# A change to a kernel

A Trainium2 kernel in Tile for eight cores. Each change is traced through the code before it is run; then its result is given, and at the end why.

## The inputs

From the reference program:

~~~python
D_MODEL = 1024
BATCH = 1
SEQ = 1024
DEPTH = 1
D_MIX = D_MODEL
D_HYENA = D_MIX // 2
D_ATTN = D_MIX - D_HYENA
HEAD_DIM = 64
N_Q_HEADS = D_ATTN // HEAD_DIM
N_KV_HEADS = N_Q_HEADS // 4
GQA_GROUP = N_Q_HEADS // N_KV_HEADS
WINDOW = 128
BLOCK = 128
ROPE_THETA = 10000.0
HYENA_ORDER = 2
SHORT_CONV = 3
FILTER_EMB = 33
FILTER_HIDDEN = 64
N_DIRS = 2
DECAY_TARGET = 1e-2
FAST_DECAY_PCT = 0.3
SLOW_DECAY_PCT = 1.5
EPS = 1e-6
N_HY_PROJ = (HYENA_ORDER + 1) * D_HYENA
D_KV = N_KV_HEADS * HEAD_DIM
D_IN = N_HY_PROJ + D_HYENA + D_ATTN + 2 * D_KV + D_ATTN
kernel_name = "hymba_hyena_swa_hybrid_encoder"
F32 = jnp.float32
_drawn_inputs = setup_float32
def setup_float32(seed: int = 0) -> dict:
    key = jax.random.key(0)
    ks = jax.random.split(key, 24)
    nrm = lambda k, shape, s: jax.random.normal(k, shape, F32) * s
    return {
        'x': nrm(ks[0], (BATCH, SEQ, D_MODEL), 1.0),
        'norm_g': 1.0 + nrm(ks[1], (DEPTH, D_MODEL), 0.02),
        'w_in': nrm(ks[2], (DEPTH, D_MODEL, D_IN), D_MODEL ** -0.5),
        'conv_w': nrm(ks[3], (DEPTH, SHORT_CONV, N_HY_PROJ), SHORT_CONV ** -0.5),
        'conv_b': nrm(ks[4], (DEPTH, N_HY_PROJ), 0.01),
        'filt_w1': nrm(ks[5], (DEPTH, FILTER_EMB, FILTER_HIDDEN), FILTER_EMB ** -0.5),
        'filt_b1': nrm(ks[6], (DEPTH, FILTER_HIDDEN), 0.1),
        'filt_w2': nrm(ks[7], (DEPTH, FILTER_HIDDEN, FILTER_HIDDEN), FILTER_HIDDEN ** -0.5),
        'filt_b2': nrm(ks[8], (DEPTH, FILTER_HIDDEN), 0.1),
        'filt_w3': nrm(ks[9], (DEPTH, FILTER_HIDDEN, FILTER_HIDDEN), FILTER_HIDDEN ** -0.5),
        'filt_b3': nrm(ks[10], (DEPTH, FILTER_HIDDEN), 0.1),
        'filt_w4': nrm(ks[11], (DEPTH, FILTER_HIDDEN, HYENA_ORDER * N_DIRS * D_HYENA), FILTER_HIDDEN ** -0.5),
        'filt_sin_freq': 1.0 + nrm(ks[12], (DEPTH, FILTER_HIDDEN), 0.02),
        'hyena_bias': nrm(ks[13], (DEPTH, HYENA_ORDER, D_HYENA), 1.0),
        'q_norm_g': 1.0 + nrm(ks[14], (DEPTH, HEAD_DIM), 0.02),
        'k_norm_g': 1.0 + nrm(ks[15], (DEPTH, HEAD_DIM), 0.02),
        'attn_sink': nrm(ks[16], (DEPTH, N_Q_HEADS), 0.5),
        'hy_out_norm_g': 1.0 + nrm(ks[17], (DEPTH, D_HYENA), 0.02),
        'attn_out_norm_g': 1.0 + nrm(ks[18], (DEPTH, D_ATTN), 0.02),
        'w_out': nrm(ks[19], (DEPTH, D_MIX, D_MODEL), D_MIX ** -0.5),
    }
def setup_float32(seed=0):
    import zlib
    import numpy as np
    out = dict(_drawn_inputs(seed))
    spreads = {}
    factors = {'filt_sin_freq': 4.912,
     'q_norm_g': 8.0,
     'k_norm_g': 8.0,
     'attn_sink': 8.0,
     'hy_out_norm_g': 35.867,
     'attn_out_norm_g': 34.316,
     'conv_b': 4.243}
    for name, (base, spread) in spreads.items():
        noise = np.random.default_rng([zlib.crc32(name.encode()), seed]).standard_normal(out[name].shape)
        drawn = base * np.exp(spread * noise) if base else spread * noise
        out[name] = __import__('jax').numpy.asarray(drawn.astype(out[name].dtype))
    for name, factor in factors.items():
        out[name] = (out[name] * factor).astype(out[name].dtype)
    return out
def setup_inputs():
    return {k: jnp.asarray(v).astype(jnp.bfloat16) for k, v in setup_float32(0).items()}
~~~

## The kernel

This version passes the check below.

~~~python
import math
import numpy as np
import ml_dtypes
import concourse.bass as bass
from concourse import mybir
from concourse.libnrt import PhysicalAddress, logical_to_physical_core_id, get_dma_mask_from_physical
BF = mybir.dt.bfloat16
F32 = mybir.dt.float32
ALU = mybir.AluOpType
ACTF = mybir.ActivationFunctionType
AX = mybir.AxisListType
NEG = -1.0e30
MAGIC = 12582912.0
EPS = 1e-6
def input_shard_spec():
    eight = ("core_a", "core_b", "hbm")
    return {
        "hyena_bias": (None, None, eight),
        "attn_sink": (None, eight),
        "hy_out_norm_g": (None, eight),
        "attn_out_norm_g": (None, eight),
    }
def _tables():
    bf = ml_dtypes.bfloat16
    n = np.arange(512)
    half = np.pi * np.outer(2 * n + 1, 2 * n + 1) / 2048.0
    cs = np.stack([np.cos(half), np.sin(half)])
    cs = cs.reshape(2, 4, 128, 512).transpose(2, 0, 1, 3)
    full = np.pi * np.outer(n, 2 * n + 1) / 1024.0
    ck = np.stack([np.cos(full), np.sin(full)])
    ck = ck.reshape(2, 4, 128, 512).transpose(2, 0, 1, 3)
    L = 1024
    t = np.linspace(0.0, 1.0, L)
    bands = 16
    f = np.linspace(1e-4, bands - 1, bands)
    w = 2.0 * np.pi * np.arange(L) / L
    z = np.concatenate([t[:, None], np.cos(w[:, None] * f), -np.sin(w[:, None] * f)], axis=1)
    zt = np.zeros((128, 512))
    zt[0:33] = z[:512].T
    zt[64:97] = z[512:].T
    lo = math.log(1e-2) / 1.5
    hi = math.log(1e-2) / 0.3
    delta = np.abs(np.linspace(lo, hi, 512))
    tt = np.arange(512)
    def dec(idx):
        return np.exp(-np.outer(idx / 1023.0, delta))
    d_f = dec(tt)
    d_b = d_f.copy()
    d_b[0] = 0.0
    d_2 = dec(512 + tt)
    d_3 = dec(512 - tt)
    d_3[0] = 0.0
    dd = np.stack([d_f, d_b, d_2, d_3])
    dd = dd.reshape(4, 4, 128, 8, 64).transpose(3, 2, 1, 0, 4)
    pos = np.arange(1024)
    inv = 10000.0 ** (-np.arange(32) / 32.0)
    ang = pos[:, None] * inv[None, :]
    rope = np.stack([np.cos(ang), np.sin(ang)], axis=1).reshape(8, 128, 2, 32).transpose(1, 0, 2, 3)
    m = np.arange(128)
    ident = np.eye(128)
    sd = (m[:, None] == m[None, :] - 1).astype(float)
    su = (m[:, None] == m[None, :] + 1).astype(float)
    ed = np.zeros((128, 128))
    ed[127, 0] = 1.0
    eu = np.zeros((128, 128))
    eu[0, 127] = 1.0
    edge = ed + eu
    edge[64, :] = 1.0
    one0 = np.zeros((128, 128))
    one0[0, :] = 1.0
    ml = np.where(m[None, :] >= m[:, None], 0.0, NEG)
    mr = np.where(m[None, :] <= m[:, None], 0.0, NEG)
    mats = np.stack([ident, sd, su, edge, ml, 0 * ident, mr, one0], axis=1)
    return dict(
        cs=np.ascontiguousarray(cs).astype(bf),
        ck=np.ascontiguousarray(ck).astype(bf),
        zt=np.ascontiguousarray(zt).astype(np.float32),
        dd=np.ascontiguousarray(dd).astype(bf),
        rope=np.ascontiguousarray(rope).astype(np.float32),
        mats=np.ascontiguousarray(mats).astype(bf),
    )
def _peers(arm, count=8):
    me = arm.logical % 8
    base = arm.logical - me
    for d in range(count):
        r = (me + d) % 8
        ph = logical_to_physical_core_id(base + r, arm.node_id_4)
        pa = PhysicalAddress.from_phys(ph, node_id=arm.node_id_4)
        full = get_dma_mask_from_physical(int(arm) % 128, ph)
        yield d, r, pa, [e for e in range(16) if full >> e & 1]
def kernel(tc, ins, outs):
    nc = tc.nc
    Pool = mybir.EngineType.Pool
    tb = {k: nc.inline_tensor(v, name=f"tab_{k}") for k, v in _tables().items()}
    out = outs[0][0]
    x = ins["x"][0]
    w_in = ins["w_in"][0]
    V, S, G, T = nc.vector, nc.scalar, nc.gpsimd, nc.tensor
    ds = bass.ds
    pid = nc.sync.partition_id()
    kvo = (pid // 4) * 64
    off = pid * 64
    with tc.sbuf_pool(name="sb", bufs=1) as sb, tc.sbuf_pool(name="wk", bufs=2) as wk, \
            tc.psum_pool(name="ps", bufs=2) as psp:
        def bank(tag, name="ps"):
            return psp.tile([128, 512], F32, name=name + tag, tag=tag)
        def tbank(name="tp"):
            return psp.tile([128, 8, 128], BF, name=name, tag="t")
        recvH = sb.tile([128, 4, 128], BF, name="recvH")
        recvA = sb.tile([128, 4, 128], BF, name="recvA")
        rsH = sb.tile([128, 8], F32, name="rsH")
        rsA = sb.tile([128, 8], F32, name="rsA")
        big = sb.tile([128, 8, 1024], BF, name="big")
        shared = [recvH[:], recvA[:], rsH[:], rsA[:], big[:]]
        mats = sb.tile([128, 8, 128], BF, name="mats")
        xs = sb.tile([128, 8, 1024], BF, name="xs", tag="xs")
        wA = sb.tile([128, 8, 192], BF, name="wA")
        wB = sb.tile([128, 8, 320], BF, name="wB")
        zt = sb.tile([128, 512], F32, name="zt")
        mw = sb.tile([64, 3, 64], BF, name="mw")
        mv = sb.tile([128, 4], BF, name="mv")
        mwf = sb.tile([128, 3, 128], F32, name="mwf")
        nhalf = sb.tile([128, 16], F32, name="nhalf")
        eb = sb.tile([128, 8, 3, 64], BF, name="eb")
        V.memset(eb[:], 0.0)
        V.memset(mwf[:], 0.0)
        V.memset(nhalf[:], -0.5)
        zeros = sb.tile([128, 512], BF, name="zeros")
        V.memset(zeros[:], 0.0)
        w3 = w_in.rearrange("(k p) n -> p k n", p=128)
        x8 = x.rearrange("(i p) n -> p i n", p=128)
        def tile_load(name, shape, src, dt=BF, eng=None):
            t = sb.tile(shape, dt, name=name)
            (eng or nc.sync).dma_start(out=t[:], in_=src)
            return t
        for i in range(4):
            nc.sync.dma_start(out=xs[:, i], in_=x8[:, i])
        nc.scalar.dma_start(out=mats[:, 0], in_=tb["mats"][:, 0])
        dsin = sb.tile([128, 8], F32, name="dsin")
        S.activation(dsin[:], zeros[:, 0:8], ACTF.Sin)
        nc.scalar.dma_start(out=zt[:], in_=tb["zt"][:])
        ngr = sb.tile([8, 128], BF, name="ngr")
        nc.scalar.dma_start(out=ngr[:], in_=ins["norm_g"][0].rearrange("(k p) -> k p", p=128))
        def vec2(q, nm):
            G.dma_start(out=mv[:, q:q + 1], in_=ins[nm][0].rearrange("(a p o) -> a p o", a=1, o=1).broadcast_to([2, 64, 1]))
        vec2(1, "filt_sin_freq")
        vec2(0, "filt_b1")
        G.dma_start(out=mw[0:33, 0, :], in_=ins["filt_w1"][0])
        G.dma_start(out=mw[0:64, 1, :], in_=ins["filt_w2"][0])
        vec2(2, "filt_b2")
        G.dma_start(out=mw[0:64, 2, :], in_=ins["filt_w3"][0])
        vec2(3, "filt_b3")
        for g in range(3):
            nc.sync.dma_start(out=wA[:, :, g * 64:(g + 1) * 64], in_=w3[:, :, ds(off + 512 * g, 64)])
        for i in range(4, 6):
            nc.sync.dma_start(out=xs[:, i], in_=x8[:, i])
        cw = tile_load("cw", [128, 3, 3, 64], ins["conv_w"][0].rearrange("j (g c) -> j g c", g=3)[:, :, ds(off, 64)].partition_broadcast(128))
        for i in range(6, 8):
            nc.sync.dma_start(out=xs[:, i], in_=x8[:, i])
        nc.sync.dma_start(out=mats[:, 1:4], in_=tb["mats"][:, 1:4])
        cbr = sb.tile([128, 3, 64], BF, name="cbr")
        nc.sync.dma_start(out=cbr[64:65], in_=ins["conv_b"][0].rearrange("(a g c) -> a g c", a=1, g=3)[:, :, ds(off, 64)])
        w4 = sb.tile([128, 4, 64], BF, name="w4")
        w4src = ins["filt_w4"][0].rearrange("m (o c) -> m o c", o=4)[:, :, ds(off, 64)]
        nc.sync.dma_start(out=w4[0:64], in_=w4src)
        nc.sync.dma_start(out=w4[64:128], in_=w4src)
        ddt = sb.tile([128, 4, 4, 64], BF, name="ddt")
        nc.sync.dma_start(out=ddt[:], in_=tb["dd"].rearrange("r p a b c -> r p (a b c)")[ds(pid, 1)].rearrange("r p (a b c) -> (r p) a b c", a=4, b=4))
        for g, o in enumerate((2688 + kvo, 2048 + off, 2560 + kvo, 1536 + off, 2816 + off)):
            nc.sync.dma_start(out=wB[:, :, g * 64:(g + 1) * 64], in_=w3[:, :, ds(o, 64)])
        tK = tile_load("tK", [128, 2, 4, 512], tb["ck"][:])
        hbias = tile_load("hbias", [128, 2, 64], ins["hyena_bias"][0].partition_broadcast(128))
        qkg = sb.tile([128, 2, 64], BF, name="qkg")
        nc.sync.dma_start(out=qkg[:, 0, :], in_=ins["q_norm_g"][0].partition_broadcast(128))
        nc.sync.dma_start(out=qkg[:, 1, :], in_=ins["k_norm_g"][0].partition_broadcast(128))
        rope = tile_load("rope", [128, 8, 2, 32], tb["rope"][:], F32)
        tC = tile_load("tC", [128, 2, 4, 512], tb["cs"][:])
        nc.sync.dma_start(out=mats[:, 4:8], in_=tb["mats"][:, 4:8])
        sink_b = tile_load("sink_b", [128, 1], ins["attn_sink"][0].partition_broadcast(128))
        gain = sb.tile([128, 2, 64], BF, name="gain")
        nc.sync.dma_start(out=gain[:, 0, :], in_=ins["hy_out_norm_g"][0].partition_broadcast(128))
        nc.sync.dma_start(out=gain[:, 1, :], in_=ins["attn_out_norm_g"][0].partition_broadcast(128))
        xres = tile_load("xres", [128, 1024], x[ds(pid * 128, 128), :])
        ident = mats[:, 0, :]
        def pw5(ap):
            G.tensor_tensor(ap, ap, nhalf[:, 0:ap.shape[-1]], op=ALU.pow)
        with tc.collective(replica_groups=[list(range(8))], shared_outs=shared, sems=8) as cc:
            semA, semH, semL, semL2, semG = cc.sems[0], cc.sems[1], cc.sems[2], cc.sems[3], cc.sems[4:8]
            mvf = sb.tile([128, 8], F32, name="mvf")
            def mlp_const(layer):
                if layer == 0:
                    V.tensor_scalar(mvf[:, 4:5], mv[:, 1:2], 1.0 / (2 * math.pi), None, op0=ALU.mult)
                q = (0, 2, 3)[layer]
                V.tensor_scalar(mvf[:, 5 + layer:6 + layer], mv[:, q:q + 1], mvf[:, 4:5], None, op0=ALU.mult)
                n = 33 if layer == 0 else 64
                G.tensor_copy(mwf[0:n, layer, 0:64], mw[0:n, layer])
                G.tensor_copy(mwf[64:64 + n, layer, 64:128], mw[0:n, layer])
            hT = sb.tile([128, 520], BF, name="hT")
            V.memset(hT[:, 512:520], 0.0)
            def mlp(layer, hcur):
                mlp_const(layer)
                ps = bank("c")
                T.matmul(ps[:], mwf[:, layer, :], hcur[:], start=True, stop=True)
                uu = wk.tile([128, 512], F32, name="uu", bufs=1)
                V.tensor_scalar(uu[:], ps[:], mvf[:, 4:5], mvf[:, 5 + layer:6 + layer], op0=ALU.mult, op1=ALU.add)
                rr = wk.tile([128, 512], F32, name="rr", bufs=1)
                V.tensor_scalar(rr[:], uu[:], MAGIC, MAGIC, op0=ALU.add, op1=ALU.subtract)
                V.tensor_tensor(uu[:], uu[:], rr[:], op=ALU.subtract)
                h = wk.tile([128, 512], F32, name="hcur", bufs=1) if layer < 2 else hT[:, 0:512]
                S.activation(h[:] if layer < 2 else h, uu[:], ACTF.Sin, scale=6.2831845)
                return h
            ng = sb.tile([128, 8], F32, name="ng")
            def norm_gain():
                ngp = tbank("ngp")
                T.transpose(ngp[:, 0, 0:8], ngr[:], ident[0:8, 0:8])
                V.tensor_scalar(ng[:], ngp[:, 0, 0:8], 32.0, None, op0=ALU.mult)
            xT = sb.tile([128, 8, 1024], BF, name="xT")
            sse = sb.tile([128, 8], F32, name="sse")
            rstd = sb.tile([128, 8], F32, name="rstd")
            rhalf = sb.tile([128, 8], F32, name="rhalf")
            def stats(i):
                junk = wk.tile([128, 1024], BF, name="junk")
                S.activation(junk[:], xs[:, i], ACTF.Square, accum_out=sse[:, i:i + 1])
                if i % 2:
                    c = slice(i - 1, i + 1)
                    G.tensor_scalar(sse[:, c], sse[:, c], 1024 * EPS, None, op0=ALU.add)
                    G.tensor_tensor(rstd[:, c], sse[:, c], nhalf[:, 0:2], op=ALU.pow)
            def xtr(i):
                tp = tbank()
                for k in range(8):
                    T.transpose(tp[:, k, :], xs[:, i, k * 128:(k + 1) * 128], ident)
                V.tensor_copy(xT[:, :, i * 128:(i + 1) * 128], tp[:])
            pA = sb.tile([128, 8, 192], BF, name="pA")
            pw = sb.tile([128, 8, 3, 192], BF, name="pw")
            u = sb.tile([128, 8, 192], BF, name="u")
            def proj_hy(i):
                ps = bank("p")
                for k in range(8):
                    T.matmul(ps[:, 0:192], xT[:, k, i * 128:(i + 1) * 128], wA[:, k, :], start=(k == 0), stop=(k == 7))
                S.activation(pA[:, i, :], ps[:, 0:192], ACTF.Copy, scale=rstd[:, i:i + 1])
                V.tensor_tensor(pw[:, i], pA[:, i:i + 1, :].broadcast_to([128, 3, 192]), cw[:].rearrange("p j g c -> p j (g c)"), op=ALU.mult)
            def edge_hy(i):
                f = lambda t: t.rearrange("p g c -> p (g c)")
                if i < 7:
                    G.tensor_copy(f(eb[96:128, i + 1]), pw[96:128, i, 0, :])
                if i > 0:
                    G.tensor_copy(f(eb[0:32, i - 1]), pw[0:32, i, 2, :])
            def conv_hy(i):
                ps = bank("p")
                mm = [(1, pw[:, i, 0, :]), (0, pw[:, i, 1, :]), (2, pw[:, i, 2, :]), (3, eb[:, i].rearrange("p g c -> p (g c)"))]
                for n, (a, b) in enumerate(mm):
                    T.matmul(ps[:, 0:192], mats[:, a, :], b, start=(n == 0), stop=(n == len(mm) - 1))
                S.copy(u[:, i, :], ps[:, 0:192])
            w4lo = sb.tile([128, 256], BF, name="w4lo")
            w4hi = sb.tile([128, 256], BF, name="w4hi")
            hR = sb.tile([128, 512], BF, name="hR")
            PQ = sb.tile([128, 4, 2, 3, 2, 64], BF, name="PQ")
            K0 = sb.tile([128, 2, 2, 4, 64], BF, name="K0")
            Kx = sb.tile([128, 2, 2, 4, 2, 64], BF, name="Kx")
            def filters():
                w4f = w4[:].rearrange("p o c -> p (o c)")
                G.tensor_copy(w4lo[0:64, :], w4f[0:64, :])
                G.tensor_copy(w4hi[64:128, :], w4f[64:128, :])
                for a in range(4):
                    ps1 = bank("c")
                    T.matmul(ps1[:, 0:256], hT[:, a * 128:(a + 1) * 128], w4lo[:], start=True, stop=True)
                    T.matmul(ps1[:, 256:512], hT[:, a * 128:(a + 1) * 128], w4hi[:], start=True, stop=True)
                    ps2 = bank("l")
                    T.matmul(ps2[:, 0:256], hR[:, a * 128:(a + 1) * 128], w4lo[:], start=True, stop=True)
                    g = wk.tile([128, 3, 2, 2, 64], BF, name="g")
                    V.tensor_tensor(g[:, 0], ps1[:, 0:256].rearrange("p (o d c) -> p o d c", o=2, d=2),
                                    ddt[:, a:a + 1, 0:2, :].broadcast_to([128, 2, 2, 64]), op=ALU.mult)
                    V.tensor_tensor(g[:, 1].rearrange("p o d c -> p (o d) c"), ps1[:, 256:512].rearrange("p (o c) -> p o c", o=4),
                                    ddt[:, a, 2:3, :].broadcast_to([128, 4, 64]), op=ALU.mult)
                    V.tensor_tensor(g[:, 2].rearrange("p o d c -> p (o d) c"), ps2[:, 0:256].rearrange("p (o c) -> p o c", o=4),
                                    ddt[:, a, 3:4, :].broadcast_to([128, 4, 64]), op=ALU.mult)
                    G.tensor_tensor(PQ[:, a, 0, 0], g[:, 0, :, 0, :], g[:, 0, :, 1, :], op=ALU.add)
                    G.tensor_tensor(PQ[:, a, 1, 0], g[:, 0, :, 0, :], g[:, 0, :, 1, :], op=ALU.subtract)
                    V.tensor_tensor(PQ[:, a, 0, 1:3].rearrange("p k o c -> p o k c"), g[:, 1], g[:, 2], op=ALU.add)
                    V.tensor_tensor(PQ[:, a, 1, 1], g[:, 1, :, 0, :], g[:, 2, :, 0, :], op=ALU.subtract)
                    V.tensor_tensor(PQ[:, a, 1, 2], g[:, 2, :, 1, :], g[:, 1, :, 1, :], op=ALU.subtract)
            def spectra():
                for ft in range(4):
                    for h in range(2):
                        ps = bank("c")
                        for a in range(4):
                            T.matmul(ps[:, 0:384], tK[:, h, a, ft * 128:(ft + 1) * 128],
                                     PQ[:, a, h].rearrange("p k o c -> p (k o c)"), start=(a == 0), stop=(a == 3 and h == 1))
                        if h == 0:
                            T.matmul(ps[:, 0:128], mats[:, 7, :], hbias[:].rearrange("p o c -> p (o c)"), start=False, stop=True)
                        S.activation(K0[:, h, :, ft, :], ps[:, 0:128].rearrange("p (o c) -> p o c", o=2), ACTF.Copy, scale=1.0 / 512)
                        S.activation(Kx[:, h, :, ft].rearrange("p o k c -> p k o c"), ps[:, 128:384].rearrange("p (k o c) -> p k o c", k=2, o=2), ACTF.Copy, scale=1.0 / 512)
            def conv_spectral(src, order):
                ab = sb.tile([128, 2, 2, 2, 2, 64], BF, name=f"ab{order}")
                Y = sb.tile([128, 2, 2, 2, 2, 64], BF, name=f"Y{order}")
                for pr in range(2):
                    ps = bank("l")
                    for h in range(2):
                        for f2 in range(2):
                            ft = pr * 2 + f2
                            o = (h * 2 + f2) * 128
                            for a in range(4):
                                T.matmul(ps[:, o:o + 128], tC[:, h, a, ft * 128:(ft + 1) * 128],
                                         src[:, a::4, 0:64], start=(a == 0), stop=(a == 3))
                    v = ab[:, pr].rearrange("p h f b c -> p h (f b c)")
                    S.copy(ab[:, pr].rearrange("p h f b c -> p (h f b c)"), ps[:])
                    m = [wk.tile([128, 2, 2, 2, 64], BF, name=f"m{q}") for q in range(4)]
                    v8 = ab[:, pr].rearrange("p h f b c -> p h f b c")
                    for q in range(2):
                        for h in range(2):
                            V.tensor_tensor(m[q][:, h], ab[:, pr, h],
                                            K0[:, q, order, 2 * pr:2 * pr + 2, :].rearrange("p f (o c) -> p f o c", o=1).broadcast_to([128, 2, 2, 64]), op=ALU.mult)
                    for q in range(2):
                        V.tensor_tensor(m[2 + q][:].rearrange("p h f b c -> p h (f b c)"), v,
                                        Kx[:, q:q + 1, order, 2 * pr:2 * pr + 2].rearrange("p q f k c -> p q (f k c)").broadcast_to([128, 2, 256]), op=ALU.mult)
                    for q in range(2):
                        mv_ = m[q][:].rearrange("p h f b c -> p (h f) b c")
                        V.tensor_tensor(mv_, mv_, m[2 + q][:].rearrange("p h f b c -> p (h f) b c")[:, :, ::-1, :], op=ALU.add)
                    fl = lambda t, h: t[:, h].rearrange("p f b c -> p (f b c)")
                    V.tensor_tensor(fl(Y[:, pr], 0), fl(m[0], 0), fl(m[1], 1), op=ALU.subtract)
                    V.tensor_tensor(fl(Y[:, pr], 1), fl(m[0], 1), fl(m[1], 0), op=ALU.add)
                inv = bank("l", "inv")
                T.matmul(inv[:], ident, zeros[:], start=True, stop=False)
                for pr in range(2):
                    for a in range(4):
                        n = 0
                        for f2 in range(2):
                            for h in range(2):
                                T.matmul(inv[:, a * 128:(a + 1) * 128], tC[:, h, 2 * pr + f2, a * 128:(a + 1) * 128],
                                         Y[:, pr, h, f2].rearrange("p b c -> p (b c)"), start=False, stop=(n == 3 and pr == 1 and a == 3))
                                n += 1
                return inv
            z1 = sb.tile([128, 8, 64], BF, name="z1")
            def conv1():
                inv = conv_spectral(u, 0)
                for a in range(2):
                    V.tensor_tensor(z1[:].rearrange("p (b a) c -> p a b c", b=2)[:, 2 * a:2 * a + 2],
                                    inv[:, a * 256:(a + 1) * 256].rearrange("p (a b c) -> p a b c", a=2, b=2),
                                    u[:, :, 64:128].rearrange("p (b a) c -> p a b c", b=2)[:, 2 * a:2 * a + 2], op=ALU.mult)
            vv = sb.tile([128, 8, 64], BF, name="vv")
            gg = sb.tile([128, 8, 128], BF, name="gg")
            th = sb.tile([128, 8, 128], BF, name="th")
            sg = sb.tile([128, 8, 128], BF, name="sg")
            qkgf = sb.tile([128, 2, 2, 32], F32, name="qkgf")
            gsg = sb.tile([128, 2, 2, 32], F32, name="gsg")
            rC = sb.tile([128, 8, 2, 64], F32, name="rC")
            rS = sb.tile([128, 8, 2, 64], F32, name="rS")
            gainb = sb.tile([128, 128], BF, name="gainb")
            sink = sb.tile([128, 2], F32, name="sink")
            t1 = sb.tile([128, 8, 2, 64], F32, name="t1", tag="t1")
            t2 = sb.tile([128, 8, 2, 64], F32, name="t2")
            qss = sb.tile([128, 8, 2], F32, name="qss")
            nrq = sb.tile([128, 8], F32, name="nrq")
            qhl = sb.tile([128, 8, 2, 64], BF, name="qhl")
            khh = sb.tile([128, 8, 2, 64], BF, name="khh")
            kll = sb.tile([128, 8, 2, 64], BF, name="kll")
            qT = sb.tile([128, 8, 128], BF, name="qT")
            kTh = sb.tile([128, 8, 128], BF, name="kTh")
            kTl = sb.tile([128, 8, 128], BF, name="kTl")
            def attn_consts():
                G.tensor_copy(qkgf[:, 0].rearrange("p h c -> p (h c)"), qkg[:, 0])
                G.tensor_scalar(qkgf[:, 1].rearrange("p h c -> p (h c)"), qkg[:, 1], 8.0, None, op0=ALU.mult)
                G.tensor_scalar(gsg[:, :, 0, :], qkgf[:, :, 1, :], -1.0, None, op0=ALU.mult)
                G.tensor_copy(gsg[:, :, 1, :], qkgf[:, :, 0, :])
                for t in range(2):
                    for h in range(2):
                        G.tensor_tensor(rC[:, :, t, h * 32:h * 32 + 32], rope[:, :, 0, :], qkgf[:, t, h:h + 1, :].broadcast_to([128, 8, 32]), op=ALU.mult)
                        G.tensor_tensor(rS[:, :, t, h * 32:h * 32 + 32], rope[:, :, 1, :], gsg[:, t, h:h + 1, :].broadcast_to([128, 8, 32]), op=ALU.mult)
                G.tensor_scalar(gainb[:], gain[:].rearrange("p t c -> p (t c)"), 0.5 * math.sqrt(512.0), None, op0=ALU.mult)
                V.tensor_copy(sink[:, 0:1], sink_b[:])
                V.tensor_scalar(sink[:, 1:2], sink[:, 0:1], -1.0, None, op0=ALU.mult)
                V.tensor_scalar(rhalf[:], rstd[:], 0.5, None, op0=ALU.mult)
                V.tensor_scalar(sse[:], sse[:], 64 * EPS, None, op0=ALU.mult)
            def proj_b(i):
                ps = bank("p")
                for k in range(8):
                    T.matmul(ps[:, 0:320], xT[:, k, i * 128:(i + 1) * 128], wB[:, k, :], start=(k == 0), stop=(k == 7))
                qk = ps[:, 64:192].rearrange("p (t c) -> p t c", t=2)
                for t in range(2):
                    jq = wk.tile([128, 64], BF, name="jq")
                    S.activation(jq[:], qk[:, t], ACTF.Square, accum_out=qss[:, i, t:t + 1])
                V.tensor_tensor(t1[:, i], qk, rC[:, i], op=ALU.mult)
                V.tensor_tensor(t2[:, i].rearrange("p t (h c) -> p t h c", h=2), ps[:, 64:192].rearrange("p (t h c) -> p t h c", t=2, h=2)[:, :, ::-1, :],
                                rS[:, i].rearrange("p t (h c) -> p t h c", h=2), op=ALU.mult)
                S.activation(vv[:, i, :], ps[:, 0:64], ACTF.Copy, scale=rstd[:, i:i + 1])
                S.activation(gg[:, i, :], ps[:, 192:320], ACTF.Copy, scale=rstd[:, i:i + 1])
                S.activation(th[:, i, :], ps[:, 192:320], ACTF.Tanh, scale=rhalf[:, i:i + 1])
            def qk_half(hf):
                s4 = slice(4 * hf, 4 * hf + 4)
                V.tensor_tensor(qss[:, s4], qss[:, s4], sse[:, s4].rearrange("p (i o) -> p i o", o=1).broadcast_to([128, 4, 2]), op=ALU.add)
                q8 = qss[:, s4].rearrange("p i t -> p (i t)")
                pw5(q8)
                V.tensor_scalar(nrq[:, s4], qss[:, s4, 0], -1.0, None, op0=ALU.mult)
                V.tensor_tensor(t1[:, s4], t1[:, s4], t2[:, s4], op=ALU.add)
                V.tensor_tensor(t1[:, s4, 1, :], t1[:, s4, 1, :], qss[:, s4, 1:2].broadcast_to([128, 4, 64]), op=ALU.mult)
                V.tensor_copy(qhl[:, s4, 0, :], t1[:, s4, 0, :])
                S.copy(khh[:, s4], t1[:, s4, 1:2, :].broadcast_to([128, 4, 2, 64]))
                G.tensor_tensor(qhl[:, s4, 1, :], t1[:, s4, 0, :], qhl[:, s4, 0, :], op=ALU.subtract)
                V.tensor_tensor(kll[:, s4], t1[:, s4, 1:2, :].broadcast_to([128, 4, 2, 64]), khh[:, s4], op=ALU.subtract)
                for n, (src, dst) in enumerate(((qhl, qT), (khh, kTh), (kll, kTl))):
                    tp = tbank()
                    for j in range(4):
                        T.transpose(tp[:, j, :], src[:, hf * 4 + j].rearrange("p t c -> p (t c)"), ident)
                    (V.tensor_copy if n < 2 else S.copy)(dst[:, s4, :], tp[:, 0:4, :])
            def gates(hf):
                s4 = slice(4 * hf, 4 * hf + 4)
                G.tensor_tensor(gg[:, s4], gg[:, s4], gainb[:].rearrange("p (o c) -> p o c", o=1).broadcast_to([128, 4, 128]), op=ALU.mult)
                V.scalar_tensor_tensor(sg[:, s4], th[:, s4], 1.0, gg[:, s4], op0=ALU.add, op1=ALU.mult)
            mask = mats[:, 4:7, :]
            negm = sb.tile([128, 8], F32, name="negm")
            den = sb.tile([128, 8], F32, name="den")
            es = sb.tile([128, 8], F32, name="es")
            ssA = sb.tile([128, 8], F32, name="ssA")
            ssH = sb.tile([128, 8], F32, name="ssH")
            yTA = sb.tile([64, 8, 128], BF, name="yTA")
            yTH = sb.tile([64, 8, 128], BF, name="yTH")
            ygA = sb.tile([128, 8, 64], BF, name="ygA")
            ygH = sb.tile([128, 8, 64], BF, name="ygH")
            def att_scores(i):
                j0, j1 = max(i - 1, 0), min(i + 1, 7)
                n = j1 - j0 + 1
                ps = bank("c")
                T.matmul(ps[:, 0:n * 128], qT[:, i, :], kTh[:, j0:j1 + 1, :].rearrange("p j c -> p (j c)"), start=True, stop=False)
                T.matmul(ps[:, 0:n * 128], qT[:, i, :], kTl[:, j0:j1 + 1, :].rearrange("p j c -> p (j c)"), start=False, stop=True)
                lg = wk.tile([128, 384], F32, name="lg")
                V.tensor_tensor_reduce(lg[:, 0:n * 128], ps[:, 0:n * 128], mask[:, j0 - i + 1:j1 - i + 2, :].rearrange("p j c -> p (j c)"),
                                       nrq[:, i:i + 1], sink[:, 1:2], ALU.add, ALU.min, negm[:, i:i + 1])
                pe = wk.tile([128, 384], BF, name="pe")
                S.activation(pe[:, 0:n * 128], lg[:, 0:n * 128], ACTF.Exp, bias=negm[:, i:i + 1], scale=-1.0, accum_out=den[:, i:i + 1])
                return pe, j0, n
            def att_pv(i, po, pe, j0, n):
                tp = tbank()
                for j in range(n):
                    T.transpose(tp[:, j, :], pe[:, j * 128:(j + 1) * 128], ident)
                pT = wk.tile([128, 3, 128], BF, name="pT")
                V.tensor_copy(pT[:, 0:n, :], tp[:, 0:n, :])
                o = (i % 4) * 64
                for j in range(n):
                    T.matmul(po[:, o:o + 64], pT[:, j, :], vv[:, j0 + j, :], start=(j == 0), stop=(j == n - 1))
            def send(rs_blocks, recv, rs, yT, ss, sem, lsem):
                for arm in tc.SwitchCoreId([Pool]):
                    me = arm.logical % 8
                    for d, r, pa, engs in _peers(arm):
                        if r not in rs_blocks:
                            continue
                        e = [engs[(2 * d) % len(engs)], engs[(2 * d + 1) % len(engs)]]
                        m = (1 << e[0]) | (1 << e[1])
                        p0 = (me % 2) * 64
                        cc.remote_dma(recv[p0:p0 + 64, me // 2, :], yT[:, r, :], remote_sem=sem, local_sem=lsem,
                                      pid=pa.pnc, routing_id=pa.rid, dma_engine_mask=m)
                        cc.remote_dma(rs[:, me:me + 1], ss[:, r:r + 1], remote_sem=sem, local_sem=lsem,
                                      pid=pa.pnc, routing_id=pa.rid, dma_engine_mask=m)
            def att_half(hf, pend):
                po = bank("p", "po")
                s4 = slice(4 * hf, 4 * hf + 4)
                for i in range(4 * hf, 4 * hf + 4):
                    nxt = att_scores(i + 1) if i < 7 else None
                    att_pv(i, po, *pend)
                    pend = nxt
                S.activation(es[:, s4], negm[:, s4], ACTF.Exp, bias=sink[:, 0:1])
                V.tensor_tensor(den[:, s4], den[:, s4], es[:, s4], op=ALU.add)
                V.reciprocal(den[:, s4], den[:, s4])
                tp = tbank()
                for i in range(4 * hf, 4 * hf + 4):
                    o = (i % 4) * 64
                    V.scalar_tensor_tensor(ygA[:, i], po[:, o:o + 64], den[:, i:i + 1], sg[:, i, 64:128], op0=ALU.mult, op1=ALU.mult)
                    jq = wk.tile([128, 64], BF, name="jq")
                    S.activation(jq[:], po[:, o:o + 64], ACTF.Square, scale=den[:, i:i + 1], accum_out=ssA[:, i:i + 1])
                    T.transpose(tp[0:64, i % 4, :], ygA[:, i], ident)
                S.copy(yTA[:, s4], tp[0:64, 0:4])
                return pend
            wo = sb.tile([128, 8, 1024], BF, name="wo", tag="xs")
            base = sb.tile([128, 1024], F32, name="base", tag="t1")
            ob = sb.tile([128, 1024], BF, name="ob")
            def rnorm(rs, nm):
                r = sb.tile([128, 1], F32, name=f"r{nm}")
                V.reduce_sum(r[:], rs[:], axis=AX.X)
                V.tensor_scalar(r[:], r[:], 512 * EPS, None, op0=ALU.add)
                pw5(r[:])
                return r
            def out_mm(recv, k0, r, addend, dst):
                for hf in range(2):
                    cs = slice(hf * 512, (hf + 1) * 512)
                    ps = bank("p")
                    for k in range(4):
                        T.matmul(ps[:], recv[:, k, :], wo[:, k0 + k, cs], start=(k == 0), stop=(k == 3))
                    V.scalar_tensor_tensor(dst[:, cs], ps[:], r[:], addend[:, cs], op0=ALU.mult, op1=ALU.add)
            xg = sb.tile([128, 8, 64], BF, name="xg")
            z2 = sb.tile([128, 8, 64], BF, name="z2")
            def scale_w(w):
                for k in range(8):
                    V.tensor_scalar(w[:, k, :], w[:, k, :], ng[:, k:k + 1], None, op0=ALU.mult)
            V.memset(w4lo[64:128, :], 0.0)
            V.memset(w4hi[0:64, :], 0.0)
            V.memset(hR[64:128, :], 0.0)
            E = mybir.EngineType
            with tc.manual_schedule(engines={E.PE, E.DVE, E.Activation, E.Pool}):
                wps = bank("l", "warm")
                for n in range(7):
                    T.matmul(wps[:], zeros[:, 0:128], zeros[:], start=True, stop=True)
                stats(0)
                xtr(0)
                stats(1)
                xtr(1)
                norm_gain()
                stats(2)
                xtr(2)
                h1 = mlp(0, zt)
                stats(3)
                xtr(3)
                scale_w(wA)
                proj_hy(0)
                stats(4)
                xtr(4)
                proj_hy(1)
                edge_hy(0)
                G.tensor_copy(eb[64:65].rearrange("p i g c -> p i (g c)"), cbr[64:65].rearrange("p (o g) c -> p o (g c)", o=1).broadcast_to([1, 8, 192]))
                h2 = mlp(1, h1)
                stats(5)
                xtr(5)
                proj_hy(2)
                edge_hy(1)
                edge_hy(2)
                stats(6)
                xtr(6)
                proj_hy(3)
                edge_hy(3)
                stats(7)
                xtr(7)
                mlp(2, h2)
                for i in range(4, 8):
                    proj_hy(i)
                    edge_hy(i)
                    conv_hy(i - 4)
                V.tensor_copy(hR[0:64, 0:512], hT[0:64, 512:0:-1])
                for i in range(4, 8):
                    conv_hy(i)
            nc.sync.dma_start(out=wo[:], in_=ins["w_out"][0].rearrange("(k p) n -> p k n", p=128))
            attn_consts()
            filters()
            spectra()
            conv1()
            scale_w(wB)
            for hf in range(2):
                for i in range(4 * hf, 4 * hf + 4):
                    proj_b(i)
                qk_half(hf)
                gates(hf)
            pend = att_scores(0)
            pend = att_half(0, pend)
            pend = att_half(1, pend)
            send(range(8), recvA, rsA, yTA, ssA, semA, semL)
            cc.wait_inc(semL, 32, acquire_for_writing=[yTA[:], ssA[:]], block_collective=True)
            V.tensor_tensor(xg[:], u[:, :, 128:192], sg[:, :, 0:64], op=ALU.mult)
            inv = conv_spectral(z1, 1)
            for a in range(4):
                pv = inv[:, a * 128:(a + 1) * 128].rearrange("p (b c) -> p b c", b=2)
                V.tensor_tensor(ygH[:, a::4, :], pv, xg[:, a::4, :], op=ALU.mult)
                tp = tbank()
                for b in range(2):
                    T.transpose(tp[0:64, b, :], ygH[:, a + 4 * b, :], ident)
                V.tensor_tensor(z2[:, a::4, :], pv, u[:, a::4, 128:192], op=ALU.mult)
                for b in range(2):
                    jq = wk.tile([128, 64], BF, name="jq")
                    S.activation(jq[:], z2[:, a + 4 * b, :], ACTF.Square, accum_out=ssH[:, a + 4 * b:a + 4 * b + 1])
                S.copy(yTH[:, a::4, :], tp[0:64, 0:2, :])
                send((a, a + 4), recvH, rsH, yTH, ssH, semH, semL2)
            cc.wait_inc(semA, 32, acquire=[recvA[:], rsA[:]])
            ra = rnorm(rsA, "a")
            out_mm(recvA, 4, ra, xres, base)
            cc.wait_inc(semL2, 32, acquire_for_writing=[yTH[:], ssH[:]], block_collective=True)
            cc.wait_inc(semH, 32, acquire=[recvH[:], rsH[:]])
            rh = rnorm(rsH, "h")
            out_mm(recvH, 0, rh, base, ob)
            outv = out.rearrange("(r p) n -> p r n", p=128)
            for arm in tc.SwitchCoreId([Pool, mybir.EngineType.SP]):
                me = arm.logical % 8
                for d, r, pa, engs in _peers(arm):
                    if r != 0:
                        continue
                    m = 0
                    for e in engs[:8]:
                        m |= 1 << e
                    for hf in range(2):
                        cs = slice(hf * 512, (hf + 1) * 512)
                        cc.remote_dma(big[:, me, cs], ob[:, cs], remote_sem=semG[me % 4],
                                      pid=pa.pnc, routing_id=pa.rid, dma_engine_mask=m)
                if me == 0:
                    for a in range(4):
                        cc.wait_inc(semG[a], 32, acquire=[big[:, a::4, :]])
                        nc.sync.dma_start(out=outv[:, a::4, :], in_=big[:, a::4, :])
~~~

## The check

Each version is built for the chip and then run in the instruction-level simulator with its race detector on. The run must end, and the outputs must be finite and agree with the reference within bounds. A version can fail by a data race, a semaphore race, a deadlock, NaN or inf, wrong values, a read of memory that it has not written, or a refusal by the build. The simulator fills memory that was never written with NaN and refuses most reads of bytes that still belong to an earlier tile. Tile gives a tile its slot at its first write; tiles of one tag take their slots in the order in which the code first writes them, while other ready work may be reordered; a deadlock over slots is found when the kernel is built.

## Change 1, to the kernel above

~~~diff
--- before.py
+++ after.py
@@ -122,11 +122,11 @@
         mwf = sb.tile([128, 3, 128], F32, name="mwf")
         nhalf = sb.tile([128, 16], F32, name="nhalf")
         eb = sb.tile([128, 8, 3, 64], BF, name="eb")
-        V.memset(eb[:], 0.0)
+        zeros = sb.tile([128, 512], BF, name="zeros")
+        V.memset(zeros[:], 0.0)
         V.memset(mwf[:], 0.0)
         V.memset(nhalf[:], -0.5)
-        zeros = sb.tile([128, 512], BF, name="zeros")
-        V.memset(zeros[:], 0.0)
+        V.memset(eb[:], 0.0)
         w3 = w_in.rearrange("(k p) n -> p k n", p=128)
         x8 = x.rearrange("(i p) n -> p i n", p=128)
         def tile_load(name, shape, src, dt=BF, eng=None):
@@ -187,57 +187,69 @@
         with tc.collective(replica_groups=[list(range(8))], shared_outs=shared, sems=8) as cc:
             semA, semH, semL, semL2, semG = cc.sems[0], cc.sems[1], cc.sems[2], cc.sems[3], cc.sems[4:8]
             mvf = sb.tile([128, 8], F32, name="mvf")
-            def mlp_const(layer):
+            def mc(layer):
                 if layer == 0:
                     V.tensor_scalar(mvf[:, 4:5], mv[:, 1:2], 1.0 / (2 * math.pi), None, op0=ALU.mult)
                 q = (0, 2, 3)[layer]
                 V.tensor_scalar(mvf[:, 5 + layer:6 + layer], mv[:, q:q + 1], mvf[:, 4:5], None, op0=ALU.mult)
+            def mw_blocks(layer):
                 n = 33 if layer == 0 else 64
                 G.tensor_copy(mwf[0:n, layer, 0:64], mw[0:n, layer])
                 G.tensor_copy(mwf[64:64 + n, layer, 64:128], mw[0:n, layer])
             hT = sb.tile([128, 520], BF, name="hT")
             V.memset(hT[:, 512:520], 0.0)
-            def mlp(layer, hcur):
-                mlp_const(layer)
-                ps = bank("c")
-                T.matmul(ps[:], mwf[:, layer, :], hcur[:], start=True, stop=True)
-                uu = wk.tile([128, 512], F32, name="uu", bufs=1)
-                V.tensor_scalar(uu[:], ps[:], mvf[:, 4:5], mvf[:, 5 + layer:6 + layer], op0=ALU.mult, op1=ALU.add)
-                rr = wk.tile([128, 512], F32, name="rr", bufs=1)
-                V.tensor_scalar(rr[:], uu[:], MAGIC, MAGIC, op0=ALU.add, op1=ALU.subtract)
-                V.tensor_tensor(uu[:], uu[:], rr[:], op=ALU.subtract)
-                h = wk.tile([128, 512], F32, name="hcur", bufs=1) if layer < 2 else hT[:, 0:512]
-                S.activation(h[:] if layer < 2 else h, uu[:], ACTF.Sin, scale=6.2831845)
-                return h
+            ml = {-1: zt}
+            mps, muu, mrr = {}, {}, {}
+            def lm(l):
+                mps[l] = bank("c")
+                T.matmul(mps[l][:], mwf[:, l, :], ml[l - 1][:, 0:512], start=True, stop=True)
+            def lu(l):
+                muu[l] = wk.tile([128, 512], F32, name="uu", bufs=1)
+                V.tensor_scalar(muu[l][:], mps[l][:], mvf[:, 4:5], mvf[:, 5 + l:6 + l], op0=ALU.mult, op1=ALU.add)
+            def lr(l):
+                mrr[l] = wk.tile([128, 512], F32, name="rr", bufs=1)
+                V.tensor_scalar(mrr[l][:], muu[l][:], MAGIC, MAGIC, op0=ALU.add, op1=ALU.subtract)
+            def ls(l):
+                V.tensor_tensor(muu[l][:], muu[l][:], mrr[l][:], op=ALU.subtract)
+            def lsin(l):
+                ml[l] = wk.tile([128, 512], F32, name="hcur", bufs=1) if l < 2 else hT
+                S.activation(ml[l][:, 0:512], muu[l][:], ACTF.Sin, scale=6.2831845)
             ng = sb.tile([128, 8], F32, name="ng")
-            def norm_gain():
-                ngp = tbank("ngp")
-                T.transpose(ngp[:, 0, 0:8], ngr[:], ident[0:8, 0:8])
-                V.tensor_scalar(ng[:], ngp[:, 0, 0:8], 32.0, None, op0=ALU.mult)
+            ngps = []
+            def ng_pe():
+                ngps.append(bank("l", "ngp"))
+                T.matmul(ngps[0][:, 0:8], ngr[:], ident[0:8, 0:8], start=True, stop=True)
+            def ng_dve():
+                V.tensor_scalar(ng[:], ngps[0][:, 0:8], 32.0, None, op0=ALU.mult)
             xT = sb.tile([128, 8, 1024], BF, name="xT")
             sse = sb.tile([128, 8], F32, name="sse")
             rstd = sb.tile([128, 8], F32, name="rstd")
             rhalf = sb.tile([128, 8], F32, name="rhalf")
-            def stats(i):
+            def sq(i):
                 junk = wk.tile([128, 1024], BF, name="junk")
                 S.activation(junk[:], xs[:, i], ACTF.Square, accum_out=sse[:, i:i + 1])
-                if i % 2:
-                    c = slice(i - 1, i + 1)
-                    G.tensor_scalar(sse[:, c], sse[:, c], 1024 * EPS, None, op0=ALU.add)
-                    G.tensor_tensor(rstd[:, c], sse[:, c], nhalf[:, 0:2], op=ALU.pow)
-            def xtr(i):
-                tp = tbank()
+            def rs(i):
+                c = slice(i - 1, i + 1)
+                G.tensor_scalar(sse[:, c], sse[:, c], 1024 * EPS, None, op0=ALU.add)
+                G.tensor_tensor(rstd[:, c], sse[:, c], nhalf[:, 0:2], op=ALU.pow)
+            tps = {}
+            def tr(i):
+                tps[i] = tbank()
                 for k in range(8):
-                    T.transpose(tp[:, k, :], xs[:, i, k * 128:(k + 1) * 128], ident)
-                V.tensor_copy(xT[:, :, i * 128:(i + 1) * 128], tp[:])
+                    T.transpose(tps[i][:, k, :], xs[:, i, k * 128:(k + 1) * 128], ident)
+            def ev(i):
+                V.tensor_copy(xT[:, :, i * 128:(i + 1) * 128], tps[i][:])
             pA = sb.tile([128, 8, 192], BF, name="pA")
             pw = sb.tile([128, 8, 3, 192], BF, name="pw")
             u = sb.tile([128, 8, 192], BF, name="u")
-            def proj_hy(i):
-                ps = bank("p")
+            pps = {}
+            def pm(i):
+                ps = pps[i] = bank("p")
                 for k in range(8):
                     T.matmul(ps[:, 0:192], xT[:, k, i * 128:(i + 1) * 128], wA[:, k, :], start=(k == 0), stop=(k == 7))
-                S.activation(pA[:, i, :], ps[:, 0:192], ACTF.Copy, scale=rstd[:, i:i + 1])
+            def pe(i):
+                S.activation(pA[:, i, :], pps[i][:, 0:192], ACTF.Copy, scale=rstd[:, i:i + 1])
+            def pt(i):
                 V.tensor_tensor(pw[:, i], pA[:, i:i + 1, :].broadcast_to([128, 3, 192]), cw[:].rearrange("p j g c -> p j (g c)"), op=ALU.mult)
             def edge_hy(i):
                 f = lambda t: t.rearrange("p g c -> p (g c)")
@@ -245,12 +257,14 @@
                     G.tensor_copy(f(eb[96:128, i + 1]), pw[96:128, i, 0, :])
                 if i > 0:
                     G.tensor_copy(f(eb[0:32, i - 1]), pw[0:32, i, 2, :])
-            def conv_hy(i):
-                ps = bank("p")
+            cps = {}
+            def cm(i):
+                ps = cps[i] = bank("p")
                 mm = [(1, pw[:, i, 0, :]), (0, pw[:, i, 1, :]), (2, pw[:, i, 2, :]), (3, eb[:, i].rearrange("p g c -> p (g c)"))]
                 for n, (a, b) in enumerate(mm):
                     T.matmul(ps[:, 0:192], mats[:, a, :], b, start=(n == 0), stop=(n == len(mm) - 1))
-                S.copy(u[:, i, :], ps[:, 0:192])
+            def ce(i):
+                S.copy(u[:, i, :], cps[i][:, 0:192])
             w4lo = sb.tile([128, 256], BF, name="w4lo")
             w4hi = sb.tile([128, 256], BF, name="w4hi")
             hR = sb.tile([128, 512], BF, name="hR")
@@ -258,9 +272,6 @@
             K0 = sb.tile([128, 2, 2, 4, 64], BF, name="K0")
             Kx = sb.tile([128, 2, 2, 4, 2, 64], BF, name="Kx")
             def filters():
-                w4f = w4[:].rearrange("p o c -> p (o c)")
-                G.tensor_copy(w4lo[0:64, :], w4f[0:64, :])
-                G.tensor_copy(w4hi[64:128, :], w4f[64:128, :])
                 for a in range(4):
                     ps1 = bank("c")
                     T.matmul(ps1[:, 0:256], hT[:, a * 128:(a + 1) * 128], w4lo[:], start=True, stop=True)
@@ -494,53 +505,56 @@
             V.memset(w4hi[0:64, :], 0.0)
             V.memset(hR[64:128, :], 0.0)
             E = mybir.EngineType
+            def wscale(w, k, eng):
+                if eng is S:
+                    S.activation(w[:, k, :], w[:, k, :], ACTF.Copy, scale=ng[:, k:k + 1])
+                else:
+                    eng.tensor_scalar(w[:, k, :], w[:, k, :], ng[:, k:k + 1], None, op0=ALU.mult)
+            def bias_rows():
+                G.tensor_copy(eb[64:65].rearrange("p i g c -> p i (g c)"), cbr[64:65].rearrange("p (o g) c -> p o (g c)", o=1).broadcast_to([1, 8, 192]))
+            wps = bank("l", "warm")
+            def w4_split():
+                w4f = w4[:].rearrange("p o c -> p (o c)")
+                G.tensor_copy(w4lo[0:64, :], w4f[0:64, :])
+                G.tensor_copy(w4hi[64:128, :], w4f[64:128, :])
+            def warm(n):
+                for _ in range(n):
+                    T.matmul(wps[:], zeros[:, 0:128], zeros[:], start=True, stop=True)
             with tc.manual_schedule(engines={E.PE, E.DVE, E.Activation, E.Pool}):
-                wps = bank("l", "warm")
-                for n in range(7):
-                    T.matmul(wps[:], zeros[:, 0:128], zeros[:], start=True, stop=True)
-                stats(0)
-                xtr(0)
-                stats(1)
-                xtr(1)
-                norm_gain()
-                stats(2)
-                xtr(2)
-                h1 = mlp(0, zt)
-                stats(3)
-                xtr(3)
-                scale_w(wA)
-                proj_hy(0)
-                stats(4)
-                xtr(4)
-                proj_hy(1)
-                edge_hy(0)
-                G.tensor_copy(eb[64:65].rearrange("p i g c -> p i (g c)"), cbr[64:65].rearrange("p (o g) c -> p o (g c)", o=1).broadcast_to([1, 8, 192]))
-                h2 = mlp(1, h1)
-                stats(5)
-                xtr(5)
-                proj_hy(2)
-                edge_hy(1)
-                edge_hy(2)
-                stats(6)
-                xtr(6)
-                proj_hy(3)
-                edge_hy(3)
-                stats(7)
-                xtr(7)
-                mlp(2, h2)
-                for i in range(4, 8):
-                    proj_hy(i)
-                    edge_hy(i)
-                    conv_hy(i - 4)
-                V.tensor_copy(hR[0:64, 0:512], hT[0:64, 512:0:-1])
-                for i in range(4, 8):
-                    conv_hy(i)
+                seq = """
+                W7 s0 s1 s2 s3 P0 t0 e0 t1 e1 R1 ng nd t2 e2 R3 t3 e3 c0 L0
+                a0 a1 a2 a3 b4 b5 b6 b7
+                p0 u0 s4 x0 P1 t4 r0 q0 e4 p1 S0 s5 R5 t5 x1 e5 y0 p2 L1 y1 x2 c1 h0 h1 BR W4
+                s6 t6 p3 h2 u1 e6 x3 y2 p4 r1 q1 s7 t7 S1 R7 e7 y3 x4 P2 p5 h3 d0 c2 y4 v0 x5 L2 h4 y5
+                p6 d1 h5 u2 v1 x6 r2 q2 d2 S2 y6 h6 v2 p7 x7 d3 y7 h7 v3 hR d4 v4 d5 v5 d6 v6 d7 v7
+                """.split()
+                fn = dict(s=sq, P=mw_blocks, t=tr, e=ev, R=rs, c=mc, L=lm, p=pm, u=lu, r=lr, q=ls, S=lsin, x=pe, y=pt, h=edge_hy, d=cm, v=ce)
+                for op in seq:
+                    if op == "W7":
+                        warm(7)
+                    elif op == "ng":
+                        ng_pe()
+                    elif op == "nd":
+                        ng_dve()
+                    elif op[0] == "a":
+                        wscale(wA, int(op[1]), S)
+                    elif op[0] == "b":
+                        wscale(wA, int(op[1]), V)
+                    elif op == "BR":
+                        bias_rows()
+                    elif op == "W4":
+                        w4_split()
+                    elif op == "hR":
+                        V.tensor_copy(hR[0:64, 0:512], hT[0:64, 512:0:-1])
+                    else:
+                        fn[op[0]](int(op[1]))
+                filters()
+                for k in range(8):
+                    wscale(wB, k, S if k % 2 else V)
+                spectra()
+                attn_consts()
             nc.sync.dma_start(out=wo[:], in_=ins["w_out"][0].rearrange("(k p) n -> p k n", p=128))
-            attn_consts()
-            filters()
-            spectra()
             conv1()
-            scale_w(wB)
             for hf in range(2):
                 for i in range(4 * hf, 4 * hf + 4):
                     proj_b(i)
~~~

### Trace

1. Hunks, in order.
 - Preamble: `zeros` is created and set first, and the `eb` memset moves last. Same buffers, same values.
 - `mlp` is split into `mc`, `mw_blocks`, `lm`, `lu`, `lr`, `ls`, `lsin`: `mvf`, `mwf`, tag "c", and the single-slot `uu`, `rr`, `hcur`.
 - `norm_gain` becomes `ng_pe`/`ng_dve`: a matmul into tag "l" instead of a transpose into tag "t".
 - `stats` becomes `sq`/`rs`, and `xtr` becomes `tr`/`ev` (tag "t").
 - `proj_hy` becomes `pm`/`pe`/`pt`, and `conv_hy` becomes `cm`/`ce` (both tag "p").
 - The `w4lo`/`w4hi` copies move out of `filters` into `w4_split`.
 - The body becomes a string `seq` run through `fn`. `filters`, the `wB` scaling, `spectra` and `attn_consts` move inside the manual schedule.

2. Preamble: all memsets stay on `V` and precede every reader in the code. `S.activation(dsin[:], zeros[:, 0:8], ...)` comes after `V.memset(zeros[:], 0.0)`. Closed.

3. Dispatch: can a token reach the wrong function? "W7", "ng", "nd", "a", "b", "BR", "W4" and "hR" are taken before `fn[op[0]]`. The remaining first letters s P t e R c L p u r q S x y h d v are all keys. The helpers `pe` and `rs` share names with locals or parameters only, such as `pe = wk.tile(...)` in `att_scores` and the argument `rs` of `send`. Closed by Python scope.

4. `ng_pe`: `T.matmul(ngps[0][:, 0:8], ngr[:], ident[0:8, 0:8], ...)` has K=8, M=128, N=8, both operands bf16 and the output fp32 in PSUM, so the product is `ngr` transposed. `nd` scales it by 32, before a0. For a0 to a3, `scale=ng[:, k:k + 1]` is an fp32 per-partition operand, which the Trainium skill's ScalarE page allows. Blocks 0 to 3 go to `S` and 4 to 7 to `V`, each once, before p0. Closed.

5. Slots of tag "t": t0 e0 t1 e1 t2 e2 t3 e3, then t4..e4, t5..e5, t6..e6, t7..e7. At most one is unread at any new write, with two slots. Tag "l" holds `wps` (W7) and `ngp` (ng, read at nd), both finished before `filters` writes its first `ps2`. Closed.

6. Slots of tag "p", the likeliest deadlock. p0 x0, p1 x1, p2 x2, p3 x3, p4 x4 alternate: p3 comes after x2, and p4 comes after x3. Then p5 and d0 take both slots, with x4 already written above; v0 and x5 free them before p6 and d1. v1 and x6 come before d2, v2 before p7, x7 before d3, and afterwards each d is followed by its v. No allocation waits on a release placed later in the code. Closed.

7. MLP chain: c0 and P0 precede L0 and u0. Then u0, r0, q0, S0, L1 follow. P1 comes before L1, and c1 before u1. S1 rewrites `hcur` after L1 has read it. P2 and c2 come before L2 and u2. The second `uu` is written at u1, after S0 has read the first. S2 precedes hR, and column 512 of `hT` has its memset. Closed.

8. Statistics: R1 follows s0 s1; R3 follows s2 s3; R5 follows s4 s5; R7 follows s6 s7. Readers: x0 and x1 after R1, x2 and x3 after R3, x4 and x5 after R5, x6 and x7 after R7. Closed.

9. Is each `pw[:, i]` written before its readers? The only writer is `pt(i)`, token y: `V.tensor_tensor(pw[:, i], pA[:, i:i + 1, :]...`. The readers are `edge_hy(i)`, token h, and `cm(i)`, token d.
 - y0 y1 come in line 3 of the string, before h0 h1. Good.
 - Line 4 begins `s6 t6 p3 h2 u1 e6 x3 y2`. Token h2 stands before y2.
 - Is there another y2 earlier? Line 3 reads `y0 p2 L1 y1 x2 c1 h0 h1 BR W4`. x2 writes `pA[:, 2]` only, and y2 is absent.
 - y3 then h3, y4 then h4, y5 then h5, y6 then h6, y7 then h7 are all in the right order. Only index 2 is reversed.

10. What h2 does: `G.tensor_copy(f(eb[96:128, i + 1]), pw[96:128, i, 0, :])` reads `pw[96:128, 2, 0, :]` into `eb[96:128, 3]`, and `G.tensor_copy(f(eb[0:32, i - 1]), pw[0:32, i, 2, :])` reads `pw[0:32, 2, 2, :]` into `eb[0:32, 1]`. Does an earlier write cover those bytes? `pw` has its own name, one slot and no memset. y0 and y1 write only indices 0 and 1.

11. Could the tracking of dependencies save it? Dependencies follow code order, so h2 gets no edge to the later y2; instead y2 gets a write-after-read edge on h2. The Pool copy is therefore held before the write on every schedule, which makes it an ordered read of bytes never written rather than a race. No cycle arises: h2 waits only on earlier work.

12. Where the bytes would go: d1 multiplies `mats[:, 3, :]` by `eb[:, 1]`, and d3 by `eb[:, 3]`. Zeros in the edge matrix do not remove a NaN, so `u[:, 1]` and `u[:, 3]` would be NaN. The read at h2 comes first.

13. Remaining places. `w4_split` (W4) follows the memsets of the opposite halves, and both precede `filters`. `eb` for the other tiles: d0 needs h1 and BR, d2 needs h1 and h3, d4 h3 and h5, d5 h4 and h6, d6 h5 and h7, d7 h6; all are in order. `wB` is scaled once for k 0 to 7 before `proj_b`. `attn_consts` rescales `sse` after R7 and before `qk_half`. No fault in these.

14. Weighing: slots, operands and names close, so the build should finish. The certain fault is h2 ahead of y2: Pool copies `pw[:, 2]` before anything has written it, on every schedule. The forecast is a read of never-written memory; the NaN fill means it might instead be reported as NaN.

Verdict before the run: it reads memory that it has not written, or goes out of bounds (chance of passing: 3 in 100).

### Result

The version read memory that it had not written, or went out of bounds.

~~~text
concourse.bass_interp.WorkerFailure: Worker process crashed during simulation: 1 (exit code 1), 2 (exit code 1), 3 (exit code 1), 4 (exit code 1), 5 (exit code 1), 6 (exit code 1), 7 (exit code 1), 8 (exit code 1)
Worker 1 raised RuntimeError: Attempt to read data for sbuf tensor pw_195 (id: 44) accessed memory that's uninitialized
(The other workers' errors are in this exception's `raised`, and on stderr.)
~~~

## Trying a fix

Step 9 found this fault. The message's `pw_195`, refused as uninitialized in Workers 1 to 8, is `pw`: token `h2` reads `pw[:, 2]` ahead of `y2`. The repair must put `y2` first and keep `h2` before `d1` and `d3`; no other index is reversed.

~~~diff
--- before.py
+++ after.py
@@ -526,5 +526,5 @@
                 a0 a1 a2 a3 b4 b5 b6 b7
                 p0 u0 s4 x0 P1 t4 r0 q0 e4 p1 S0 s5 R5 t5 x1 e5 y0 p2 L1 y1 x2 c1 h0 h1 BR W4
-                s6 t6 p3 h2 u1 e6 x3 y2 p4 r1 q1 s7 t7 S1 R7 e7 y3 x4 P2 p5 h3 d0 c2 y4 v0 x5 L2 h4 y5
+                s6 t6 p3 u1 e6 x3 y2 h2 p4 r1 q1 s7 t7 S1 R7 e7 y3 x4 P2 p5 h3 d0 c2 y4 v0 x5 L2 h4 y5
                 p6 d1 h5 u2 v1 x6 r2 q2 d2 S2 y6 h6 v2 p7 x7 d3 y7 h7 v3 hR d4 v4 d5 v5 d6 v6 d7 v7
                 """.split()
~~~

With `h2` right after `y2`, the Pool copies read written bytes and gain a read-after-write edge. `h2` still precedes `d1` and `d3`, and it allocates nothing, so slot counts and space stay as they were. The other tokens, the single-slot `uu`, `rr` and `hcur`, and tags "t", "p", "c" and "l" recount cleanly. What remains is a fault further on that the stopped simulation hid, such as in the enlarged manual block; that risk looks small. Chance of passing: 91 in 100.

The patched version passed the check.

The run confirms that `y2` before `h2` is enough for the check; the patched version was not run on a chip. The patch cures the fault, adds no more order than needed and keeps every other token in place; it gives up only the early Pool copies. "in Workers 1 to 8" overreads the message: all eight crashed, but `pw_195` is quoted from "Worker 1 raised RuntimeError" alone. No other place needs mending.

## Why change 1 failed

A read takes its dependency from writes that stand earlier in the code; a write placed later is itself held behind the read. Before the change `proj_hy(2)`, which held the write of `pw[:, 2]`, stood ahead of `edge_hy(2)`, and that alone protected the copies.

By the code a chip would be harmed too: d1 and d3 would multiply stale halo rows from `eb` into `u[:, 1]` and `u[:, 3]` (not run).

The trace in hindsight. Step 9 decided it, by matching each h against its y, and a recount of all eight pairs agrees. Steps 9 and 11 hold.

The result settles the doubt left in step 14: the read itself is reported, before any NaN reaches an output. The patched version leaves every other token of `seq` where it was, so its pass agrees with the closures of steps 4 to 8 in the simulator. The NaN of step 12 was never reached in a run.

To carry over. When a helper is split into separately scheduled steps listed by token, match, for every index, the token that writes each tile slice against every token that reads it, since a read placed earlier in the code gets no dependency on the later write.
